# A change to a kernel

A Trainium2 kernel in raw Bass. Each change is traced through the code before it is run; then its result is given, and at the end why.

## The inputs

From the reference program:

~~~python
D_MODEL = 1024
BATCH = 1
SEQ = 512
DEPTH = 2
BLOCK = 128
A_HEADS = 8
A_HEAD_DIM = 64
A_WIDTH = A_HEADS * A_HEAD_DIM
DILATED = ((128, 1), (512, 4), (2048, 16))
B_WIDTH = D_MODEL - A_WIDTH
SCONV_WIDTH = 3
IN_SPLITS = (A_WIDTH, A_WIDTH, A_WIDTH, B_WIDTH, B_WIDTH, B_WIDTH)
IN_WIDTH = sum(IN_SPLITS)
RET_HEADS = 4
RET_KDIM = D_MODEL // RET_HEADS
RET_VDIM = 2 * D_MODEL // RET_HEADS
RET_CHUNK = 128
ROPE_BASE = 10000.0
D_FF = 2816
FFN_CONV_WIDTH = 3
EPS = 1e-6
N_EVEN = (DEPTH + 1) // 2
N_ODD = DEPTH // 2
HEAD_DIM = 64
NSA_HEADS = 8
NSA_KV_HEADS = 2
NSA_GROUP = NSA_HEADS // NSA_KV_HEADS
SB_HEADS = 8
CMP_BLOCK = 32
CMP_STRIDE = 16
SLC_BLOCK = 64
SLC_TOPK = 16
WINDOW = 512
WIN_QBLOCK = 128
SLC_QCHUNK = 64
SB_QBLOCK = 128
CONV_WIDTH = 3
ROPE_THETA = 10000.0
RMS_EPS = 1e-6
NEG_INF = -1e30
FORCE_BONUS = 1e4
NSA_WIDTH = NSA_HEADS * HEAD_DIM
KV_WIDTH = NSA_KV_HEADS * HEAD_DIM
SB_WIDTH = SB_HEADS * HEAD_DIM
IN_WIDTH_2 = sum(IN_SPLITS_2)
def setup_inputs(seed=0):
    out = dict(first_inputs(seed))
    for name, value in second_inputs(seed + 1).items():
        if name != "x":
            out[name + "_2"] = value
    return out
def setup_inputs(seed=0):
    import zlib
    import numpy as np
    out = dict(_drawn_inputs(seed))
    spreads = {}
    factors = {'even_q_gain': 8.0,
     'even_k_gain': 8.0,
     'ret_gn_gain': 5.057,
     'g_pre_mix_2': 2.805,
     'ck_pe_2': 8.0,
     'ck_b1_2': 26.536,
     'cv_pe_2': 8.0,
     'cv_b1_2': 35.29,
     'g_post_mix_2': 3.507,
     'g_pre_ffn_2': 3.097,
     'conv_b_2': 5.909,
     'g_post_ffn_2': 4.352}
    for name, (base, spread) in spreads.items():
        noise = np.random.default_rng([zlib.crc32(name.encode()), seed]).standard_normal(out[name].shape)
        drawn = base * np.exp(spread * noise) if base else spread * noise
        out[name] = jnp.asarray(drawn.astype(out[name].dtype))
    for name, factor in factors.items():
        out[name] = (out[name] * factor).astype(out[name].dtype)
    return out
~~~

## The kernel

This version passes the check below. Parts that the changes do not touch are left out, as marked.

~~~python
import math
from collections import namedtuple
from contextlib import ExitStack
import numpy as np
import concourse.bass as bass
from concourse import mybir
F32 = mybir.dt.float32
F32R = mybir.dt.float32r
I32 = mybir.dt.int32
ALU = mybir.AluOpType
ACT = mybir.ActivationFunctionType
AX = mybir.AxisListType
S = 512
NQ = 4
DT = 8
# ... lines 16 to 41 left out
        self.handle, self.count, self.at = handle, 0, {}
    def tell(self, *events, by=1):
        self.count += by
        for event in events:
            assert self.at.setdefault(event, self.count) == self.count, event
        return self.handle
# ... lines 48 to 50 left out
    def wait_ge(self, flag, event):
        if self.engine is None:
            return
        v = flag.at[event]
        if self.seen.get(id(flag), 0) < v:
            self.seen[id(flag)] = v
            self.engine.wait_ge(flag.handle, v)
# ... lines 58 to 60 left out
class Weights:
    def __init__(self):
        self.units, self.pieces, self.first, self.final, self.raws = [], [], {}, {}, {}
    def unit(self, src, width, piece):
        u = len(self.units)
        self.units.append((src, width, range(len(self.pieces), len(self.pieces) + width // piece if piece else len(self.pieces))))
        if piece:
            self.pieces += [(u, c, piece) for c in range(0, width, piece)]
    def stationary(self, src, u, keys, nk):
        base = len(self.pieces)
        for i in range(len(keys) * nk // 8):
            self.unit(src[u + i], UNIT, HALF)
        for i, k in enumerate(keys):
            self.first[k], self.final[k] = base + i * nk // 4, base + ((i + 1) * nk - 1) // 4
        return u + len(keys) * nk // 8
    def moving(self, src, u, key, n, per):
        self.first[key] = len(self.pieces)
        for k in range(0, DT, per):
            self.unit(src[u + k // per][:, 0:min(per, DT - k) * n], min(per, DT - k) * n, n)
        self.final[key] = len(self.pieces) - 1
    def raw(self, src, key):
        self.raws[key] = len(self.units)
        self.unit(src, UNIT, 0)
    def ahead(self, key):
        return min([self.final[key] + 3] + [self.final["n", l, 7] for l in range(2) if key[:2] == ("n", l)])
def weights(D):
    W = Weights()
# ... lines 88 to 95 stand in the diff
        W.stationary(D[f"w_up{f}"], u, [("up", f, i) for i in range(5, 2 * FT)], DT)
        W.stationary(D[f"w_down{f}"], 0, [("down", f, j) for j in range(DT)], FT)
    ffn(0)
    u = W.stationary(D["w_ret"], 0, [("r", "g")], 32)
    W.moving(D["w_ret_v"], 0, ("rv", 0), 512, 2)
    for h in range(4):
        u = W.stationary(D["w_ret"], u, [("rg", h, m) for m in range(4)], DT)
        if h < 3:
            u = W.stationary(D["w_ret"], u, [("rqk", h + 1, i) for i in range(4)], DT)
            W.moving(D["w_ret_v"], 4 * (h + 1), ("rv", h + 1), 512, 2)
    u = W.stationary(D["w_ret_out"], 0, [("ro", "g")], 48)
    W.stationary(D["w_ret_out"], u, [("ro", j) for j in range(3, DT)], 16)
    ffn(1)
    for l in range(2):
        u = W.stationary(D[f"w_in{l}"], 0, [("n", l, "g")], 40)
        u = W.stationary(D[f"w_in{l}"], u, [("n", l, j) for j in range(5, 8)], DT)
        for i in range(4):
            W.raw(D[f"w1_{l}"][i], ("w1", l, i))
        W.moving(D[f"w_tm{l}"], 0, ("tm", l), 280, 3)
        u = W.stationary(D[f"w_in{l}"], u, [("sb", l, j) for j in range(8)], DT)
        W.moving(D[f"w_sbv{l}"], 0, ("sbv", l), 512, 2)
        W.stationary(D[f"w_in{l}"], u, [("gm", l, j) for j in range(16)], DT)
        W.stationary(D[f"w_proj{l}"], 0, [("y", l, i) for i in range(16)], 4)
        W.stationary(D[f"w_out{l}"], 0, [("wo", l, j) for j in range(DT)], DT)
# ... lines 120 to 122 left out
class Kit:
    def wh(self, p, a, w):
        return self.WH[:, p % SPLIT * HALF + a:p % SPLIT * HALF + a + w]
    def wl(self, p, a, w):
        return self.WL[:, p % SPLIT * HALF + a:p % SPLIT * HALF + a + w]
    def raw(self, p):
        u, c, w = self.W.pieces[p]
        return self.RB[:, u % RING * UNIT + c:u % RING * UNIT + c + w]
    def slot(self, u):
        return self.RB[:, u % RING * UNIT:(u % RING + 1) * UNIT]
    def landed(self, u):
        return (self.F.land0, self.F.land1, self.F.land2, self.F.land3)[u % RING]
# ... lines 135 to 146 left out
    def den(self, t, u, a, n=1):
        at = 128 + 16 * (t % 2) + 4 * a + u
        return self.SM[:, at:at + n]
    def big(self, at, n=S):
        return self.BIG[:, at:at + n]
    def bigr(self, at, n=S):
        return self.BIGR[:, at:at + n]
    def cs(self, name, n=128):
        return self.C[:, CST[name]:CST[name] + n]
    def vec(self, name, i=0):
        return self.VC[:, VEC[name] + i:VEC[name] + i + 1]
    def up(self, i):
        return self.big((2 * FT - 1 - i) * S) if i < 10 else self.tmp(2 * i % 5)
# ... lines 160 to 165 left out
def bc(ap, dims):
    return bass.AP(ap.tensor, ap.offset, [list(ap.ap[0])] + [list(d) for d in dims])
def memory(nc, ctx):
    K = Kit()
    def sb(name, n, dt=F32):
        return ctx.enter_context(nc.sbuf_tensor(name, [128, n], dt))
    K.X = sb("x", DT * S)
    at = nc.sbuf_base
    K.XH = sb("xh", DT * S, F32R)
    K.XM = nc.alloc_sbuf_tensor_at("xm", [128, DT * S], F32, offset=at)
    K.XL = sb("xl", DT * S, F32R)
    K.RB = sb("ring", RING * UNIT)
    K.WH = sb("wh", SPLIT * HALF, F32R)
    K.WL = sb("wl", SPLIT * HALF, F32R)
# ... lines 180 to 186 stand in the diff
    K.ROPE = sb("rope", 2 * S)
    K.RSB = sb("rs", S)
    K.C = sb("cst", NCST)
    K.SM = sb("sm", 256)
    K.VC = sb("vec", NVEC)
    K.BK = [ctx.enter_context(nc.psum_tensor(f"bank{i}", [128, 512], F32)) for i in range(8)]
    K.F = Flags(*[Flag(ctx.enter_context(nc.semaphore(f"s_{name}"))) for name in FLAGS])
    K.place = {}
    B, BR, PP = K.BIG, K.BIGR, K.PP
# ... lines 196 to 202 stand in the diff
    K.RQ = [K.big(16384 + j * S) for j in range(4)]
    K.RV = B[:, 18432:20480]
    K.WT = [K.big(20480 + j * S) for j in range(4)]
    K.cosr, K.sinr = PP[:, 2048:2560], PP[:, 2560:3072]
    K.NQT = [K.big(j * S) for j in range(4)]
    K.KSL, K.KWN, K.KC, K.VCB = K.big(2048), K.big(2560), K.big(3072, 544), K.big(3616, 544)
    K.kcr, K.vcr = (t.rearrange("p (n r) -> p n r", r=16) for t in (K.KC, K.VCB))
    K.TM = K.big(4160, 1120)
    K.tmq = K.TM.rearrange("p (q n) -> p q n", q=NQ)
    K.SBQ = [K.big(5280 + j * S) for j in range(4)]
    K.SBK = [K.big(7328 + j * S) for j in range(4)]
    K.SBV, K.CS = K.big(9376, 2048), K.big(19616, 1024)
    K.GM = [K.big(11424 + j * S) for j in range(16)]
    K.ropes = [K.KC[:, 16:528], *K.NQT, K.KSL, K.KWN]
    K.hid, K.gates = K.big(20640, 128), K.big(20896, 96)
    K.gv = K.gates.rearrange("p (q n) -> p q n", q=NQ)
    K.kcc, K.vcc = K.big(20992, 64), B[0:64, 21056:21184]
    off = {3: 0, 2: 128, 1: 384, 0: 768}
    K.SPB = [K.big(2048 + off[0]), K.big(3328 + off[0]), K.big(20640 + off[0]), K.CS[:, 0:512]]
    K.SPH = [{kt: K.bigr(o + off[kt], S - 128 * kt) for kt in (1, 2, 3)} for o in (2048, 3328, 20640)]
    K.SPH.append({1: K.bigr(20128, 384), 2: K.bigr(4608, 256), 3: K.bigr(20512, 128)})
    K.SPL = [{kt: K.TMPR[:, o + off[kt]:o + off[kt] + S - 128 * kt] for kt in (1, 2, 3)} for o in (0, 768, 1536)]
    K.SPL.append({1: K.bigr(21920, 384), 2: K.TMPR[:, 2304:2560], 3: K.bigr(22304, 128)})
    K.TN = K.bigr(4864, 256)
# ... lines 227 to 229 left out
def even_steps(K):
    out = []
    for j in range(4):
        for qts in ((3,), (2, 0), (1,)):
            pairs = []
            for qt, at in zip(qts, (0, 384)):
                pairs.append([Unit(K.Q[j], K.Q[4 + j], lambda kt, h=2 * j + i: K.VT[:, kt * S + h * 64:kt * S + (h + 1) * 64],
                                   K.DIL, 64 * i, qt, at, ("qk", j), ("qk", 4 + j), ("freed", "e", "v", 3), True, True, None,
                                   None) for i in range(2)])
            out.append(Step(pairs, None, None, ("on", "e", j) if qts == (1,) else None, K.Q[j]))
    return out
def nsa_steps(K, l):
    out = []
    for j in range(4):
        for m, parts in enumerate((((3, 1, 0),), ((3, 2, 0),), ((2, 1, 0), (0, 1, 384)), ((2, 2, 0), (0, 2, 384)),
                                   ((1, 1, 0), (1, 2, 256)))):
            pairs = []
            for qt, br, at in parts:
                pair = []
                for kv in range(2):
                    h, v0 = 4 * kv + j, (br - 1) * 128 + 64 * kv
                    pair.append(Unit(K.NQT[j], (K.KSL, K.KWN)[br - 1], lambda kt, v0=v0: K.TM[:, kt * 280 + v0:kt * 280 + v0 + 64],
                                     K.cs("causal", 512), 64 * kv, qt, at, ("rope", l, 1 + j), ("rope", l, 4 + br),
                                     ("freed", "tm", l, 3), False, br == 2, K.gv[:, qt, 3 * h + br:3 * h + br + 1],
                                     ("gates", l)))
                pairs.append(pair)
            early = 0 if j == 0 and m == 0 else j + 1 if m == 2 and j < 3 else None
            out.append(Step(pairs, early, j if m == 0 else None, ("on", l, j) if m == 4 else None, K.NQT[j]))
    return out
# ... lines 259 to 265 stand in the diff
        ("n", 0): ("g_pre_mix_2", 0), ("f", 2): ("g_pre_ffn_2", 0), ("n", 1): ("g_pre_mix_2", 8), ("f", 3): ("g_pre_ffn_2", 8)}
POOLED = (("f", 2), ("n", 1), ("f", 3))
FUNC = (ACT.Silu, ACT.Silu, ACT.Gelu_apprx_tanh, ACT.Gelu_apprx_tanh)
def taps(K, f, i):
    c = i // 2 + i % 2 * FT
# ... lines 271 to 277 left out
def build(nc, D, out):
    with ExitStack() as ctx:
        K = memory(nc, ctx)
        K.D, K.out, K.W = D, out, weights(D)
# ... lines 282 to 301 left out
def sync_program(e, q, K):
    F, W = K.F, K.W
    e.dma_start(K.x(0), K.D["x"][:, 0:S]).then_inc(F.x0.tell("x", by=16), 16)
    for u, (src, width, pieces) in enumerate(W.units):
        if u >= RING:
            before = W.units[u - RING][2]
            for p in before:
                q.wait_ge(F.hi, ("piece", p))
                q.wait_ge(F.lo, ("piece", p))
            if len(before) == 0:
                q.wait_ge(F.attn, ("unit", u - RING))
        if u == 0:
            e.dma_start(K.slot(u)[:, 0:HALF], src[:, 0:HALF]).then_inc(F.first.tell("first", by=16), 16)
            e.dma_start(K.slot(u)[:, HALF:width], src[:, HALF:width]).then_inc(K.landed(u).tell(("unit", u), by=16), 16)
        else:
            e.dma_start(K.slot(u)[:, 0:width], src).then_inc(K.landed(u).tell(("unit", u), by=16), 16)
        if u == RING - 1:
            e.dma_start(K.VC[:, 8:NVEC], K.D["vec"][:, 8:NVEC]).then_inc(F.vec.tell("vec", by=16), 16)
            e.dma_start(K.C[:, :], K.D["cst"]).then_inc(F.cst.tell("cst", by=16), 16)
            e.dma_start(K.POSI, bass.AP(K.D["pos"].tensor, 0, [[0, 128], [1, S]])).then_inc(F.pos.tell("pos", by=16), 16)
            e.dma_start(K.DIL, K.D["dil"]).then_inc(F.dil.tell("dil", by=16), 16)
# ... lines 323 to 329 left out
    q.wait_ge(F.proj, ("tile", "down", 3, DT - 1))
def tensor_program(e, q, K):
    F, W, BK = K.F, K.W, K.BK
    vacated = {}
    at = [-1, 0]
    turn = [[5, 6, 7], 0]
    def empty(b):
        for flag, event in vacated.get(b, ()):
            q.wait_ge(flag, event)
# ... lines 339 to 342 left out
    def take():
        if at[1] == 0:
            at[0] += 1
        p, c = at[0], at[1]
        at[1] = (at[1] + 1) % 4
        return p, c
    def high(o, p, c, oh, start):
        if c == 0:
            q.wait_ge(F.hi, ("piece", p))
        e.matmul(o, K.wh(p, c * 128, 128), oh, start=start, stop=False, skip_group_check=True)
        if c == 0:
            q.wait_ge(F.lo, ("piece", p))
        e.matmul(o, K.wl(p, c * 128, 128), oh, start=False, stop=False, skip_group_check=True)
    def low(o, p, c, ol, stop, *events):
# ... lines 357 to 359 left out
        if events:
            m.then_inc(F.proj.tell(*events), 1)
# ... lines 362 to 369 left out
    def steps(key, nk, operand, freed, b=None, hooks={}):
        b = next_bank() if b is None else b
        K.place[key] = b
# ... lines 373 to 383 left out
        vacated[b] = [(freed, ("freed", *key))]
# ... lines 385 to 403 left out
    def by_token(key, n, s, flag, hooks={}):
        for k in range(DT):
            at[0] += 1
            p = at[0]
            q.wait_ge(F.hi, ("piece", p))
            q.wait_ge(F.act, ("xh", s, k))
            q.wait_ge(F.dve, ("xl", s, k))
            for i in range(NQ):
                if k == 0:
                    empty(i)
                    vacated[i] = [(flag, ("freed", *key, i))]
                c = slice(k * S + i * 128, k * S + (i + 1) * 128)
                o = BK[i][:, 0:n]
                e.matmul(o, K.XH[:, c], K.wh(p, 0, n), start=k == 0, stop=False)
                e.matmul(o, K.XL[:, c], K.wh(p, 0, n), start=False, stop=False)
                if i == 0:
                    q.wait_ge(F.lo, ("piece", p))
                m = e.matmul(o, K.XH[:, c], K.wl(p, 0, n), start=False, stop=k == DT - 1)
                events = [("tile", *key, i)] if k == DT - 1 else []
                if i == NQ - 1:
                    events.append(("piece", p))
                if events:
                    m.then_inc(F.proj.tell(*events), 1)
            if k in hooks:
                hooks[k]()
    def sums(s, slot, b=2, apart=None):
        q.wait_ge(F.pool if s in POOLED else F.dve, ("sq", s))
        q.wait_ge(F.cst, "cst")
        empty(b)
        vacated[b] = [(F.dve, ("ms", s))]
# ... lines 434 to 445 left out
        vacated[b] = [(freed, event)]
# ... lines 447 to 450 left out
    def norm(s, first=1, second=3):
# ... lines 452 to 458 left out
    def fills(gens):
        gens = list(gens)
        def fill(n):
            while n > 0 and gens:
                try:
                    next(gens[0])
                    n -= 1
                except StopIteration:
                    gens.pop(0)
        return fill
    half = [None]
    def soft(L, steps, fill, upto):
        n = len(steps)
        for t in range(n + 3):
# ... lines 473 to 499 left out
            fill(each // 2)
            if 0 <= t - 3 < n:
                step = steps[t - 3]
# ... lines 503 to 509 left out
                for pair in step.pairs:
                    for kt in range(pair[0].qt + 1):
                        for i, u in enumerate(pair):
# ... lines 513 to 520 left out
    def cmp_turn(l, j):
# ... lines 522 to 524 left out
        empty(b)
        for i in range(NQ):
            c0 = (4 * j + i) * 64
            m = e.transpose(BK[b][0:64, i * 128:(i + 1) * 128], K.CS[:, c0:c0 + 64], K.cs("ident"))
        m.then_inc(F.attn.tell(("ct", l, j)), 1)
        vacated[b] = [(F.act, ("ct", l, j))]
# ... lines 531 to 533 left out
    tile(("e", 3), DT, xn(s), F.dve, norm(s, 2, 4))
    for j in range(3):
        square_sums(j)
    for j in range(4, 8):
        tile(("e", j), DT, xn(s), F.dve)
# ... lines 539 to 559 stand in the diff
        q.wait_ge(F.act, ("oh", "e", k))
        return K.bigr(8192 + k * S)
    def mixed_low(k):
        q.wait_ge(F.dve, ("ol", "e", k))
        return K.bigr(12288 + k * S)
# ... lines 565 to 567 left out
    def hidden(f):
        def oh(k):
            q.wait_ge(F.act, ("hh", f, k))
            return K.bigr(k * S)
        def ol(k):
            q.wait_ge(F.dve, ("hl", f, k))
            return K.bigr((FT + k) * S)
# ... lines 575 to 639 left out
    for l in range(2):
        s = ("n", l)
        def rotated(r):
# ... lines 643 to 645 left out
            e.matmul(BK[b][:, :], K.cs("rot"), K.tmp(2 * r % 4), start=True, stop=True).then_inc(F.attn.tell(("rot", l, r)), 1)
# ... lines 647 to 658 left out
        for i in range(2):
# ... lines 660 to 666 left out
            for part in range(2):
                u = W.raws["w1", l, 2 * i + part]
                q.wait_ge(K.landed(u), ("unit", u))
# ... lines 670 to 675 left out
                m.then_inc(F.attn.tell(("cmp", l, i, part), ("unit", u)), 1)
# ... lines 677 to 712 left out
        fill = fills(steps(("gm", l, j), DT, xn(s), F.dve) for j in range(16))
# ... lines 714 to 766 left out
        vacated[4] = [(F.act, half[0])]
# ... lines 768 to 782 left out
def scalar_program(e, q, K):
    F, W, BK = K.F, K.W, K.BK
    nxt = [0]
    def hi_to(p):
        while nxt[0] <= min(p, len(W.pieces) - 1):
            i = nxt[0]
            nxt[0] += 1
            u, c, w = W.pieces[i]
            if i == 0:
                q.wait_ge(F.first, "first")
            else:
                q.wait_ge(K.landed(u), ("unit", u))
            if i >= SPLIT:
                q.wait_ge(F.proj, ("piece", i - SPLIT))
            e.activation(K.wh(i, 0, w), K.raw(i), ACT.Copy, bias=0.0, scale=1.0).then_inc(F.hi.tell(("piece", i)), 1)
    def hi_for(key):
        hi_to(W.ahead(key))
    def prescale(s, j):
        e.activation(K.xh(j), K.x(j), ACT.Copy, bias=0.0, scale=K.vec(GAIN[s][0], GAIN[s][1] + j)).then_inc(
            F.act.tell(("xh", s, j)), 1)
    def square(s, j, src):
        e.activation(K.tmp(j % 3), src, ACT.Square, bias=0.0, scale=1.0).then_inc(F.act.tell(("sq", s, j)), 1)
    def rs_row(s):
        q.wait_ge(F.stat, ("spread", s))
        e.activation(K.RSB[:, :], BK[3][:, :], ACT.Copy, bias=0.0, scale=1.0).then_inc(F.act.tell(("rs", s)), 1)
# ... lines 808 to 820 left out
    def square_qk(j):
# ... lines 822 to 824 left out
        e.activation(K.tmp(j % 5), K.Q[j], ACT.Square, bias=0.0, scale=1.0).then_inc(F.act.tell(("qksq", j)), 1)
    def by_token(key, n, dst, s, accum=None, hooks={}):
        for k in range(DT):
            hi_to(W.first[key] + k + 3)
            if k in hooks:
                hooks[k]()
        q.wait_ge(F.pool, ("rsn", s))
        for i in range(NQ):
            q.wait_ge(F.proj, ("tile", *key, i))
            if accum is None:
                e.activation(dst(i), BK[i][:, 0:n], ACT.Copy, bias=0.0, scale=K.SM[:, 224 + i:225 + i]).then_inc(
                    F.act.tell(("freed", *key, i)), 1)
            else:
                e.activation(dst(i), BK[i][:, 0:n], ACT.Identity, bias=0.0, scale=K.SM[:, 224 + i:225 + i],
                             accum_out=accum[:, i:i + 1]).then_inc(F.act.tell(("freed", *key, i)), 1)
    def soft(L, steps, after):
        n = len(steps)
        for t in range(n + 3):
            if t < n:
                j = steps[t].early
                if j is not None:
# ... lines 846 to 848 left out
                    e.activation(K.cp(j)[0:64, :], K.bank(("ct", L[1], j))[0:64, :], ACT.Copy, bias=0.0, scale=1.0).then_inc(
# ... lines 850 to 857 left out
            if 0 <= t - 2 < n:
                for i in range(2):
                    w = width(steps[t - 2])
# ... lines 861 to 863 left out
                    e.activation(K.pt(2 * (t - 2) + i)[:, 0:w], BK[2 + i][:, 0:w], ACT.Copy, bias=0.0, scale=1.0).then_inc(
                        F.act.tell(("pt", L, t - 2, i)), 1)
            if 0 <= t - 3 < n and steps[t - 3].done is not None:
                q.wait_ge(F.attn, ("values", L, t - 3))
                e.activation(steps[t - 3].out, BK[4][:, :], ACT.Copy, bias=0.0, scale=1.0).then_inc(
                    F.act.tell(steps[t - 3].done), 1)
    def split(s, srcs, j0):
        for j, (src, flag, event) in enumerate(srcs, j0):
            q.wait_ge(flag, event)
            e.activation(K.xh(j), src, ACT.Copy, bias=0.0, scale=1.0).then_inc(F.act.tell(("xh", s, j)), 1)
    s = ("e",)
    def first_tile(j):
# ... lines 876 to 880 left out
        if j == 0:
            hi_to(0)
        square(s, j, K.x(j))
    e.dma_start(K.VC[:, 0:8], K.D["vec"][:, 0:8]).then_inc(F.gain.tell("gain", by=16), 16)
    for i, (j0, j1) in enumerate(((1, 2), (2, 4), (4, 6), (6, 8))):
        e.dma_start(K.X[:, j0 * S:j1 * S], K.D["x"][:, j0 * S:j1 * S]).then_inc(
# ... lines 887 to 891 left out
    for j in range(3):
        square_qk(j)
    for j in range(3, 8):
        hi_for(("e", j))
        square_qk(j)
# ... lines 897 to 911 stand in the diff
        if t == 13:
            mixed(2)
    q.wait_ge(F.dve, "cos")
    soft(("e", 0), even_steps(K), sconv_to)
    q.wait_ge(F.attn, ("values", ("e", 0), 11))
    e.dma_start(K.PP[:, 0:6 * S], K.D["ret"]).then_inc(F.ret.tell("ret", by=16), 16)
# ... lines 918 to 929 left out
    def ffn(f, late, feed):
        s = ("f", f)
        def begin(i):
# ... lines 933 to 938 left out
            e.activation(K.tmp((2 * i + 1) % 5), K.up(i), ACT.Identity, bias=b, scale=w[2]).then_inc(
                F.act.tell(("tap", f, i)), 1)
        def end(i):
            j, t = i // 2, K.tmp((2 * i + 1) % 5)
            if i % 2 == 0:
                q.wait_ge(F.dve, ("taps", f, i))
                e.activation(t, t, FUNC[f], bias=0.0, scale=1.0).then_inc(F.act.tell(("gate", f, j)), 1)
            else:
                q.wait_ge(F.dve, ("glu", f, j))
                e.activation(K.bigr(j * S), t, ACT.Copy, bias=0.0, scale=1.0).then_inc(F.act.tell(("hh", f, j)), 1)
        group(("up", f, "g"), 5, feed, {} if late else {3: lambda: rs_row(s)})
        p = W.first["up", f, 5]
# ... lines 951 to 980 left out
    def ret_square(h):
        for m in range(4):
            q.wait_ge(F.dve, ("oa", h, m))
            e.activation(K.tmp(1 + m), K.OA[4 * h + m], ACT.Square, bias=0.0, scale=1.0).then_inc(F.act.tell(("rsq", h, m)), 1)
    def ret_out(h, m):
        q.wait_ge(F.dve, ("og", h, m))
        e.activation(K.bigr((4 * h + m) * S), K.tmp(m), ACT.Copy, bias=0.0, scale=1.0).then_inc(
# ... lines 988 to 990 left out
    for h in range(4):
        for m in range(4):
            hi_for(("rg", h, m))
            q.wait_ge(F.dve, ("freed", "rg", h, m))
            e.activation(K.GA[4 * h + m], K.GA[4 * h + m], ACT.Silu, bias=0.0, scale=1.0).then_inc(
# ... lines 996 to 1005 left out
    def post(s, key):
        for j in range(DT):
            hi_for((*key, j))
            q.wait_ge(F.proj, ("tile", *key, j))
# ... lines 1010 to 1020 left out
    for l in range(2):
# ... lines 1022 to 1028 left out
        for i in range(2):
            q.wait_ge(F.attn, ("cmp", l, i, 1))
            e.activation(K.hb(i), BK[i][:, 0:64], ACT.Copy, bias=0.0, scale=1.0).then_inc(F.act.tell(("hb", l, i)), 1)
# ... lines 1032 to 1034 left out
            e.activation(K.hid[:, 64 + 32 * i:95 + 32 * i], K.hid[:, 32 * i:32 * i + 31], ACT.Gelu_apprx_tanh,
                         bias=K.SM[:, 160 + i:161 + i], scale=1.0).then_inc(F.act.tell(("gel", l, i)), 1)
        def compressed():
            for kv in range(2):
# ... lines 1039 to 1041 left out
                e.activation(K.vcc[r, 64 * kv:64 * kv + 64], BK[5 + kv][r, 0:64], ACT.Copy, bias=0.0,
                             scale=1.0).then_inc(F.act.tell(("vcc", l, kv), *([("vcc", l)] if kv else [])), 1)
            q.wait_ge(F.dve, ("zero", l))
            e.activation(K.kcc[0:64, 0:31], BK[4][0:64, 0:31], ACT.Copy, bias=0.0, scale=1.0).then_inc(
                F.act.tell(("kc0", l)), 1)
            e.activation(K.kcc[64:128, 32:63], BK[4][64:128, 0:31], ACT.Copy, bias=0.0, scale=1.0).then_inc(
# ... lines 1048 to 1051 left out
        e.activation(K.gv, K.tmq[:, :, 256:280], ACT.Exp, bias=0.0, scale=-1.0).then_inc(F.act.tell(("gexp", l)), 1)
        q.wait_ge(F.dve, ("csub", l))
        c2d = bc(K.CS, [[32, 32], [1, 31]])
        e.activation(c2d, c2d, ACT.Exp, bias=0.0, scale=1.0).then_inc(F.act.tell(("cexp", l)), 1)
# ... lines 1056 to 1063 left out
        e.activation(K.TN, K.C[:, CST["tri"]:CST["tri"] + 256], ACT.Copy, bias=0.0, scale=1.0).then_inc(F.act.tell(("tn", l)), 1)
        for t in range(18):
            pair = (2 * t, 2 * t + 1)
            kt = 3 - t % 4
            if t < 16:
                if t and (t - 1) % 4 < 3:
                    for n in (2 * t - 2, 2 * t - 1):
# ... lines 1071 to 1074 left out
                        e.activation(K.SPH[m % 4][kt1], K.pr(n)[:, 0:S - kt1 * 128], ACT.Copy, bias=0.0, scale=1.0).then_inc(
                            F.act.tell(("sph", l, n)), 1)
                for n in pair:
                    a = K.pr(n)[:, 0:S - kt * 128]
                    q.wait_ge(F.dve, ("zmin", l, n))
                    e.activation(a, a, ACT.Exp, bias=0.0, scale=1.0).then_inc(F.act.tell(("zexp", l, n)), 1)
                for n in pair:
                    a = K.pr(n)[:, 0:S - kt * 128]
                    q.wait_ge(F.act, ("zexp", l, n))
                    e.activation(a, a, ACT.Ln, bias=K.cs("ones", 1), scale=1.0).then_inc(F.act.tell(("zln", l, n)), 1)
            merge_to(fill_nsa(22) + 4 * (t + 1))
            if 0 <= t - 1 < 16:
                for n in (2 * t - 2, 2 * t - 1):
# ... lines 1088 to 1091 left out
                    e.activation(K.pt(n)[:, 0:w], BK[n % 4][:, 0:w], ACT.Exp, bias=0.0, scale=1.0).then_inc(
                        F.act.tell(("w", l, n)), 1)
            if t == 17:
                q.wait_ge(F.proj, ("tile", "gm", l, 15))
                split(("y", l), [(K.NQT[j], F.act, ("on", l, j)) for j in range(4)], 0)
            if 0 <= t - 2 < 16 and (t - 2) % 4 == 3:
                j = (t - 2) // 4
                q.wait_ge(F.attn, ("pv", l, 2 * t - 3))
                e.activation(K.SBQ[j], BK[4][:, :], ACT.Copy, bias=0.0, scale=1.0).then_inc(F.act.tell(("os", l, j)), 1)
        split(("y", l), [(K.SBQ[j], F.act, ("os", l, j)) for j in range(4)], 4)
        for m in range(DT):
            for i in range(2):
                q.wait_ge(F.dve, ("freed", "gm", l, m + 8 * i))
                e.activation(K.GM[m + 8 * i], K.GM[m + 8 * i], ACT.Sigmoid, bias=0.0, scale=1.0).then_inc(
# ... lines 1106 to 1108 left out
            e.activation(K.bigr(m * S), K.GM[m], ACT.Copy, bias=0.0, scale=1.0).then_inc(F.act.tell(("yh", l, m)), 1)
# ... lines 1110 to 1112 left out
def vector_program(e, q, K):
    F, W, BK = K.F, K.W, K.BK
    nxt = [0]
    def lo_to(p):
        while nxt[0] <= min(p, len(W.pieces) - 1):
            i = nxt[0]
            nxt[0] += 1
            w = W.pieces[i][2]
            q.wait_ge(F.hi, ("piece", i))
            e.tensor_tensor(K.wl(i, 0, w), K.raw(i), K.wh(i, 0, w).bitcast(F32), ALU.subtract).then_inc(
                F.lo.tell(("piece", i)), 1)
    def lo_for(key):
        lo_to(W.ahead(key))
    def prescale(s, j):
        q.wait_ge(F.act, ("xh", s, j))
        e.scalar_tensor_tensor(out=K.xl(j), in0=K.x(j), scalar=K.vec(GAIN[s][0], GAIN[s][1] + j),
                               in1=K.xh(j).bitcast(F32), op0=ALU.mult, op1=ALU.subtract).then_inc(
# ... lines 1130 to 1136 left out
    def mean_square(s, n, b=2, width=NQ):
        q.wait_ge(F.stat, ("sums", s))
        e.tensor_scalar(K.SM[:, 0:width], BK[b][:, 0:width], 1.0 / n, EPS, ALU.mult, ALU.add).then_inc(
# ... lines 1140 to 1156 left out
    def times_rs(dst, key, s, *events):
        q.wait_ge(F.proj, ("tile", *key))
        q.wait_ge(F.act, ("rs", s))
        e.tensor_tensor(dst, K.bank(key)[:, :], K.RSB[:, :], ALU.mult).then_inc(F.dve.tell(("freed", *key), *events), 1)
    def by_token(key, hooks={}):
        for k in range(DT):
            lo_to(W.first[key] + k + 3)
            if k in hooks:
                hooks[k]()
# ... lines 1166 to 1196 left out
    def split(s, srcs, j0):
        for j, src in enumerate(srcs, j0):
            q.wait_ge(F.act, ("xh", s, j))
            e.tensor_tensor(K.xl(j), src, K.xh(j).bitcast(F32), ALU.subtract).then_inc(F.dve.tell(("xl", s, j)), 1)
    s = ("e",)
    def first_tile(j):
        if j == 0:
            lo_to(0)
# ... lines 1205 to 1207 left out
    def qk_tile(j):
# ... lines 1209 to 1211 left out
        times_rs(K.Q[j], key, s, ("qkraw", j))
# ... lines 1213 to 1224 left out
    e.tensor_scalar(T0, T0, K.cs("invf", 1), None, ALU.mult).then_inc(F.dve.tell("a1"), 1)
# ... lines 1226 to 1228 left out
    e.tensor_scalar(T1, T1, 12582912.0, None, ALU.subtract).then_inc(F.dve.tell("a3"), 1)
    c1 = 6.28125
    c2 = float(np.float32(np.round((2 * math.pi - c1) * 2 ** 21) / 2 ** 21))
    for i, c in enumerate((c1, c2, 2 * math.pi - c1 - c2)):
# ... lines 1233 to 1236 left out
    e.tensor_scalar(T0, T0, 3.1415925, -3.1415925, ALU.min, ALU.max).then_inc(F.dve.tell("angle"), 1)
    q.wait_ge(F.act, "half sin")
    e.tensor_tensor(T2, T2, T2, ALU.mult).then_inc(F.dve.tell("sin2"), 1)
    q.wait_ge(F.dve, "sin2")
    e.tensor_scalar(K.ROPE[:, 0:S], T2, -2.0, 1.0, ALU.mult, ALU.add).then_inc(F.dve.tell("cos"), 1)
# ... lines 1242 to 1252 stand in the diff
        c, t = K.tmp(2 * j % 4), K.tmp((2 * j + 1) % 4)
        w = [K.vec("sconv", 3 * j + n) for n in range(3)]
        key = ("ec", f)
        if part == 0:
            times_rs(c, key, s, ("c0", j))
            q.wait_ge(F.dve, ("c0", j))
            e.tensor_tensor(c, c, K.RSB[:, :], ALU.mult).then_inc(F.dve.tell(("c1", j)), 1)
        elif part == 1:
            q.wait_ge(F.proj, ("tile", *key))
# ... lines 1262 to 1271 left out
        else:
            q.wait_ge(F.dve, ("t2", j))
            e.tensor_tensor(t, t, K.RSB[:, :], ALU.mult).then_inc(F.dve.tell(("t3", j)), 1)
            q.wait_ge(F.proj, ("tile", *key))
# ... lines 1276 to 1278 left out
    def mixed(k):
        q.wait_ge(F.act, ("oh", "e", k))
        e.tensor_tensor(K.bigr(12288 + k * S), K.Q[k - 4] if k >= 4 else K.BT[k], K.bigr(8192 + k * S).bitcast(F32),
                        ALU.subtract).then_inc(F.dve.tell(("ol", "e", k)), 1)
    def sconv_to(t):
        steps = fill_even(min(t, 14))
        while done[0] < steps // 8:
# ... lines 1286 to 1292 stand in the diff
        if t == 14:
            mixed(2)
    q.wait_ge(F.act, "half sin")
    q.wait_ge(F.dil, "dil")
    soft(("e", 0), even_steps(K), sconv_to)
    for k in range(3, DT):
        mixed(k)
    def residual(key, s):
        for j in range(DT):
# ... lines 1302 to 1304 left out
            q.wait_ge(F.proj, ("tile", *at))
# ... lines 1306 to 1311 left out
    def ffn(f, late, feed):
# ... lines 1313 to 1335 left out
        def rest(j):
            q.wait_ge(F.act, ("hh", f, j))
            e.tensor_tensor(K.bigr((FT + j) * S), K.tmp((4 * j + 3) % 5), K.bigr(j * S).bitcast(F32), ALU.subtract).then_inc(
# ... lines 1339 to 1377 left out
    def rotate(h, which):
        keys = [("r", "g", 2 * which + i) if h == 0 else ("rqk", h, 2 * which + i) for i in range(2)]
        for i in range(2):
            q.wait_ge(F.proj, ("tile", *keys[i]))
# ... lines 1382 to 1392 left out
    def centre(h):
        for i in range(NQ):
            q.wait_ge(F.act, ("freed", "rv", h, i))
            e.tensor_scalar(K.SM[:, 148 + i:149 + i], K.SM[:, 144 + i:145 + i], -1.0 / 512, None, ALU.mult).then_inc(
# ... lines 1397 to 1399 left out
            e.tensor_scalar(v, v, K.SM[:, 148 + i:149 + i], None, ALU.add).then_inc(F.dve.tell(("rvc", h, i)), 1)
# ... lines 1401 to 1411 left out
    def ret_low(h, m):
        n = 4 * h + m
        q.wait_ge(F.act, ("oh", n))
        e.tensor_tensor(K.bigr(8192 + n * S), K.tmp(m), K.bigr(n * S).bitcast(F32), ALU.subtract).then_inc(
# ... lines 1416 to 1424 left out
    e.tensor_tensor(K.cosr, K.cosr, K.RSB[:, :], ALU.mult).then_inc(F.dve.tell("cosr"), 1)
    e.tensor_tensor(K.sinr, K.sinr, K.RSB[:, :], ALU.mult).then_inc(F.dve.tell("sinr"), 1)
# ... lines 1427 to 1486 left out
    for l in range(2):
        s = ("n", l)
        q.wait_ge(F.proj, ("tile", "down", 1 + l, DT - 1))
# ... lines 1490 to 1516 left out
        for i in range(2):
            hb, bias = K.hb(i), K.SM[:, 160 + i:161 + i]
            q.wait_ge(F.act, ("hb", l, i))
            e.tensor_tensor(bias, hb[:, 0:1], hb[:, 63:64], ALU.add).then_inc(F.dve.tell(("hbias", l, i)), 1)
            q.wait_ge(F.dve, ("hbias", l, i))
            e.tensor_tensor(bias, bias, K.vec("b1", 2 * l + i), ALU.add).then_inc(F.dve.tell(("hbias1", l, i)), 1)
# ... lines 1523 to 1530 left out
        e.memset(bc(K.CS[:, 31:32], [[32, 32], [1, 1]]), 0.0).then_inc(F.dve.tell(("zero", l)), 1)
# ... lines 1532 to 1539 left out
        for b in range(2):
# ... lines 1541 to 1546 left out
            m.then_inc(F.dve.tell(("cs", l, b)), 1)
# ... lines 1548 to 1550 left out
        q.wait_ge(F.dve, ("cs", l, 1))
        e.tensor_reduce(cm, call, AX.X, ALU.max).then_inc(F.dve.tell(("cmax", l)), 1)
        q.wait_ge(F.dve, ("cmax", l))
        e.tensor_tensor(call, call, cmb, ALU.subtract).then_inc(F.dve.tell(("csub", l)), 1)
# ... lines 1555 to 1577 left out
        for j in range(8):
            key = ("sb", l, j)
            lo_for(key)
            if j < 4:
                q.wait_ge(F.proj, ("tile", *key))
# ... lines 1583 to 1588 left out
        def merge_to(steps):
            steps = min(128, steps)
# ... lines 1591 to 1597 left out
        for t in range(18):
            if t < 16:
# ... lines 1600 to 1607 left out
                if t and (t - 1) % 4 < 3:
                    for n in (2 * t - 2, 2 * t - 1):
                        kt1, m1 = 3 - n % 8 // 2, (n // 8 * 2 + n % 2) % 4
                        q.wait_ge(F.act, ("sph", l, n))
                        e.tensor_tensor(K.SPL[m1][kt1], K.pr(n)[:, 0:S - kt1 * 128], K.SPH[m1][kt1].bitcast(F32),
                                        ALU.subtract).then_inc(F.dve.tell(("spl", l, n)), 1)
# ... lines 1614 to 1623 left out
        for m in range(DT):
            lo_for(("y", l, 2 * m))
            for i in range(2):
# ... lines 1627 to 1629 left out
                q.wait_ge(F.proj, ("tile", *key))
# ... lines 1631 to 1635 left out
            e.tensor_tensor(K.bigr((8 + m) * S), K.GM[m], K.bigr(m * S).bitcast(F32), ALU.subtract).then_inc(
# ... lines 1637 to 1652 left out
def gpsimd_program(e, q, K):
    F = K.F
    def root(s, at, width=NQ):
        q.wait_ge(F.dve, ("ms", s))
        q.wait_ge(F.cst, "cst")
        e.tensor_tensor(K.SM[:, at:at + width], K.SM[:, 0:width], K.cs("mhalf", width), ALU.pow).then_inc(
# ... lines 1659 to 1662 left out
    e.tensor_tensor(K.SM[:, 64:128], K.SM[:, 0:64], K.cs("mhalf", 64), ALU.pow).then_inc(F.pool.tell("qkrs"), 1)
# ... lines 1664 to 1722 left out
def constants():
# ... lines 1724 to 1728 left out
    put("ident", np.eye(128))
# ... lines 1730 to 1756 left out
    ang = inv[:, None] * np.arange(512, dtype=np.float32)[None, :]
    ret[:, 2048:2560] = np.cos(ang.astype(np.float64))
    ret[:, 2560:3072] = np.sin(ang.astype(np.float64))
    inv = (np.float32(10000.0) ** (-np.arange(32, dtype=np.float32) / np.float32(32))).astype(np.float32)
    put("invf", np.tile(inv, 4)[:, None])
# ... lines 1762 to 1768 stand in the diff
    t = w.reshape(k // 128, 128, m // 128, 128).transpose(2, 0, 1, 3)
    if order is not None:
        t = t[order]
    t = np.concatenate([t[:head].transpose(1, 0, 2, 3).reshape(-1, 128, 128), t[head:].reshape(-1, 128, 128)])
# ... lines 1773 to 1785 left out
def kernel(**inputs):
# ... lines 1787 to 1789 left out
    cst, sel, dil, ret = constants()
    arr = {"cst": cst, "sel": sel[None], "dil": dil, "ret": ret}
# ... lines 1792 to 1794 left out
    def put(name, x, at=0):
# ... lines 1796 to 1802 left out
    for l in range(2):
# ... lines 1804 to 1806 left out
        for i, c in enumerate(("k", "v")):
# ... lines 1808 to 1810 left out
    put("q_gain", np.tile(a["even_q_gain"][0], 2)[:, None])
    put("k_gain", np.tile(a["even_k_gain"][0], 2)[:, None])
# ... lines 1813 to 1816 left out
    arr["w_even"] = tiles(w, order, 3)
# ... lines 1818 to 1852 left out
    arrays, D = {}, {}
    for name, x in arr.items():
        x = np.ascontiguousarray(x)
        arrays[f"in_{name}"] = x
        D[name] = nc.dram_tensor(f"in_{name}", x.shape, mybir.dt.from_np(x.dtype), kind="ExternalInput").ap()
# ... lines 1858 to 1862 left out
~~~

## The check

Each version is built for the chip and then run in the instruction-level simulator with its race detector on. The run must end, and the outputs must be finite and agree with the reference within bounds. A version can fail by a data race, a semaphore race, a deadlock, NaN or inf, wrong values, a read of memory that it has not written, or a refusal by the build. The simulator fills memory that was never written with NaN and refuses most reads of bytes that still belong to an earlier tile. The race detector takes semaphore waits and drains, with what follows from them, as order. Queue order serves between TensorE's matmuls and transposes, except in the row-tile case below; on another engine it does not order a compute instruction's write after an earlier compute instruction's read, whatever the distance. It also counts as data races, when nothing orders them, two engines on one PSUM bank and 32-partition quadrant, reads included; two matmuls from different row tiles of one tiling mode into one bank and quadrant; and two Pool instructions in which different Q7 cores both read or both write the same 16 partitions, the cores being counted from each operand's start partition. A wait on an engine's compute instruction covers its earlier compute instructions. Most reads of SBUF or PSUM bytes last written under another tensor's name are refused, padding included.

## Change 1, to the kernel above

~~~diff
--- before.py
+++ after.py
@@ -88,8 +88,9 @@
     u = W.stationary(D["w_even"], 0, [("e", "g")], 24)
     u = W.stationary(D["w_even"], u, [("e", j) for j in range(3, 8)], DT)
     W.moving(D["w_even_v"], 0, ("e", "v"), 512, 2)
-    W.raw(D["sel"][0], "sel")
-    W.stationary(D["w_even"], u, [("ec", j) for j in range(12)], DT)
+    u = W.stationary(D["w_even"], u, [("ec", 0)], DT)
+    W.stationary(D["sel"], 0, ["sel"], DT)
+    W.stationary(D["w_even"], u, [("ec", j) for j in range(1, 12)], DT)
     W.stationary(D["w_even_out"], 0, [("eo", j) for j in range(DT)], DT)
     def ffn(f):
         u = W.stationary(D[f"w_up{f}"], 0, [("up", f, "g")], 40)
@@ -180,7 +181,9 @@
     at = nc.sbuf_base
     K.BIG = sb("big", 22528)
     K.BIGR = nc.alloc_sbuf_tensor_at("bigr", [128, 22528], F32R, offset=at)
+    at = nc.sbuf_base
     K.PP = sb("pp", 10 * S)
+    PPR = nc.alloc_sbuf_tensor_at("ppr", [128, 10 * S], F32R, offset=at)
     at = nc.sbuf_base
     K.TMP = sb("tmp", 5 * S)
     K.TMPR = nc.alloc_sbuf_tensor_at("tmpr", [128, 5 * S], F32R, offset=at)
@@ -196,7 +199,8 @@
     K.Q = [K.big(j * S) for j in range(8)]
     K.VT = B[:, 4096:6144]
     K.BT = [K.big(6144 + j * S) for j in range(4)]
-    K.DIL, K.RT = K.big(20640), B[0:16, 21152:21664]
+    K.DIL, K.RT = K.big(20640), K.bigr(21152)
+    K.HL = PPR[:, 2048:2240]
     K.POSI = PP[:, 0:S].bitcast(I32)
     K.GA = [K.big(j * S) for j in range(16)]
     K.OA = [K.big(8192 + j * S) for j in range(16)]
@@ -259,7 +263,7 @@
 def width(step):
     return sum((pair[0].qt + 1) * 128 for pair in step.pairs)
 def fill_even(t):
-    return 6 * (t + 1) + min(t + 4, 6)
+    return 8 + 88 * (t + 1) // 15
 def fill_nsa(t):
     return 2 * (t + 1) + (t + 1) // 2
 GAIN = {("e",): ("even_norm", 0), ("f", 0): ("ffn_norm", 0), ("r",): ("odd_norm", 0), ("f", 1): ("ffn_norm", 8),
@@ -539,21 +543,27 @@
         square_sums(j - 1)
     turn[0] = [5, 6, 7]
     by_token(("e", "v"), 512, s, F.act, {1: lambda: square_sums(7)})
-    q.wait_ge(F.pool, "qkrs")
+    q.wait_ge(F.dve, "qklow")
     for i in range(NQ):
-        m = e.transpose(BK[4][0:16, i * 128:(i + 1) * 128], K.SM[:, 64 + 16 * i:80 + 16 * i], K.cs("ident"))
+        m = e.transpose(BK[4][0:48, i * 128:(i + 1) * 128], K.HL[:, 48 * i:48 * i + 48].bitcast(F32), K.cs("ident"))
     m.then_inc(F.attn.tell("qkrow"), 1)
     fill = fills(steps(("ec", i), DT, xn(s), F.dve) for i in range(12))
-    fill(3)
-    u = W.raws["sel"]
-    q.wait_ge(K.landed(u), ("unit", u))
+    fill(8)
     q.wait_ge(F.act, "qkrow")
-    for j in range(8):
-        empty(j % 2)
-        m = e.matmul(BK[j % 2][:, :], K.slot(u)[0:16, j * 128:(j + 1) * 128], K.RT, start=True, stop=True)
-        m.then_inc(F.attn.tell(("sel", j), *([("unit", u)] if j == 7 else [])), 1)
-        vacated[j % 2] = [(F.dve, ("qk", j))]
+    for n, j in enumerate((0, 4, 1, 5, 2, 6, 3, 7)):
+        b = n % 4
+        empty(b)
+        p, c = take()
+        if c == 0:
+            q.wait_ge(F.hi, ("piece", p))
+        m = e.matmul(BK[b][:, :], K.wh(p, c * 128, 128), K.RT, start=True, stop=True)
+        if c == 3:
+            m.then_inc(F.proj.tell(("piece", p), ("sel", j)), 1)
+        else:
+            m.then_inc(F.proj.tell(("sel", j)), 1)
+        vacated[b] = [(F.dve, ("qk", j))]
     half[0] = "qkrow"
+    vacated[4] = []
     soft(("e", 0), even_steps(K), fill, fill_even)
     vacated[4] = [(F.act, half[0])]
     def mixed(k):
@@ -897,15 +907,22 @@
     q.wait_ge(F.dve, "angle")
     e.activation(K.ROPE[:, S:2 * S], K.PP[:, S:2 * S], ACT.Sin, bias=0.0, scale=1.0).then_inc(F.act.tell("sin"), 1)
     e.activation(K.PP[:, 3 * S:4 * S], K.PP[:, S:2 * S], ACT.Sin, bias=0.0, scale=0.5).then_inc(F.act.tell("half sin"), 1)
-    by_token(("e", "v"), 512, lambda i: K.VT[:, i * S:(i + 1) * S], s)
+    def qk_high():
+        q.wait_ge(F.pool, "qkrs")
+        q.wait_ge(F.dve, "qkzero")
+        e.activation(bc(K.HL, [[48, 4], [1, 16]]), bc(K.SM[:, 64:128], [[16, 4], [1, 16]]), ACT.Copy, bias=0.0,
+                     scale=1.0).then_inc(F.act.tell("qkhigh"), 1)
+    by_token(("e", "v"), 512, lambda i: K.VT[:, i * S:(i + 1) * S], s, None, {6: qk_high})
+    hi_to(W.first["e", "v"] + DT + 2)
     q.wait_ge(F.attn, "qkrow")
-    e.activation(K.RT, BK[4][0:16, :], ACT.Copy, bias=0.0, scale=1.0).then_inc(F.act.tell("qkrow"), 1)
+    e.activation(K.RT[0:48, :], BK[4][0:48, :], ACT.Copy, bias=0.0, scale=1.0).then_inc(F.act.tell("qkrow"), 1)
+    hi_to(W.final["sel"] + 3)
     def mixed(k):
         q.wait_ge(F.act if k >= 4 else F.dve, ("on", "e", k - 4) if k >= 4 else ("bt", k))
         e.activation(K.bigr(8192 + k * S), K.Q[k - 4] if k >= 4 else K.BT[k], ACT.Copy, bias=0.0, scale=1.0).then_inc(
             F.act.tell(("oh", "e", k)), 1)
     def sconv_to(t):
-        hi_to(W.first["ec", 0] + (fill_even(min(t, 14)) - 1) // 4 + 3)
+        hi_to(W.first["sel"] + (fill_even(min(t, 14)) - 1) // 4 + 3)
         if t == 12:
             mixed(0)
             mixed(1)
@@ -1242,11 +1259,18 @@
     lo_to(W.first["e", "v"] + 1 + 3)
     q.wait_ge(F.stat, ("qksq", 7))
     e.tensor_scalar(K.SM[:, 0:64], BK[4][:, 0:64], 1.0 / 64, EPS, ALU.mult, ALU.add).then_inc(F.dve.tell("qkms"), 1)
-    by_token(("e", "v"))
+    e.tensor_scalar(K.RT, K.RSB[:, :], 0.0, None, ALU.mult).then_inc(F.dve.tell("qkrt"), 1)
+    e.tensor_scalar(K.HL, K.RSB[:, 0:192], 0.0, None, ALU.mult).then_inc(F.dve.tell("qkzero"), 1)
+    def qk_low():
+        q.wait_ge(F.act, "qkhigh")
+        e.tensor_tensor(bc(K.HL[:, 32:192], [[48, 4], [1, 16]]), bc(K.SM[:, 64:128], [[16, 4], [1, 16]]),
+                        bc(K.HL.bitcast(F32), [[48, 4], [1, 16]]), ALU.subtract).then_inc(F.dve.tell("qklow"), 1)
+    by_token(("e", "v"), {6: qk_low})
+    lo_to(W.final["sel"] + 2)
     q.wait_ge(F.vec, "vec")
-    for j in range(8):
-        q.wait_ge(F.attn, ("sel", j))
-        e.scalar_tensor_tensor(out=K.Q[j], in0=K.Q[j], scalar=K.vec("q_gain" if j < 4 else "k_gain"), in1=BK[j % 2][:, :],
+    for n, j in enumerate((0, 4, 1, 5, 2, 6, 3, 7)):
+        q.wait_ge(F.proj, ("sel", j))
+        e.scalar_tensor_tensor(out=K.Q[j], in0=K.Q[j], scalar=K.vec("q_gain" if j < 4 else "k_gain"), in1=BK[n % 4][:, :],
                                op0=ALU.mult, op1=ALU.mult).then_inc(F.dve.tell(("qk", j)), 1)
     def sconv(f):
         j, part = f // 3, f % 3
@@ -1286,7 +1310,7 @@
             lo_to(W.final["ec", done[0]] + 3)
             sconv(done[0])
             done[0] += 1
-        lo_to(W.first["ec", 0] + (steps - 1) // 4 + 3)
+        lo_to(W.first["sel"] + (steps - 1) // 4 + 3)
         if t == 13:
             mixed(0)
             mixed(1)
@@ -1762,7 +1786,7 @@
     sel = np.zeros((128, 1024), np.float32)
     for j in range(8):
         for i in range(128):
-            sel[2 * j + i // 64, j * 128 + i] = 1
+            sel[[2 * j + i // 64, 32 + 2 * j + i // 64], (0, 2, 4, 6, 1, 3, 5, 7)[j] * 128 + i] = 1
     return c, sel, dil.astype(np.float32), ret
 def tiles(w, order=None, head=0):
     k, m = w.shape
~~~

### Trace

1. The hunks.
- weights: "sel" becomes a stationary unit of 2 pieces, placed between ("ec", 0) and ("ec", 1..11).
- memory: `PPR`, an F32R alias of "pp". `K.RT` becomes `bigr(21152)`, 128 partitions under the name "bigr". `K.HL = PPR[:, 2048:2240]`.
- `fill_even`: 8 + 88(t+1)//15.
- Tensor: waits on "qklow", transposes HL into BK[4][0:48], `fill(8)`, eight sel matmuls into BK[0..3] told on F.proj, `vacated[4] = []`.
- Scalar: `qk_high` hook at k=6, two `hi_to`, copy into RT[0:48], `sconv_to` based on first["sel"].
- Vector: zero RT and HL, `qk_low` hook at k=6, `lo_to(final["sel"]+2)`, gain multiply from BK[n%4].
- constants: ones in rows 2j+i//64 and 32+2j+i//64, column blocks permuted.

2. Pieces. `stationary` with one key and nk=8 makes one unit with 2 pieces, since `take` gives 4 columns of 128 per piece. With V = first["e","v"], the v pieces are V..V+7, ec0 is V+8..V+9, sel is V+10..V+11 and ec1 starts at V+12. RING is 4, from `landed`. SPLIT is not printed.

3. Arithmetic of sel. At n=0..7 the matmul uses column block n, and j runs 0,4,1,5,2,6,3,7. The constant puts j at block (0,2,4,6,1,3,5,7)[j]: j=0→0, j=4→1, j=1→2, j=5→3, j=7→7. These match. HL block i holds hi in columns 0:16, zeros in 16:32 and lo in 32:48 (`K.HL[:, 32:192]` with step 48; the last index is 32+144+15=191). After the transpose, rows 0..15 are hi and rows 32..47 are lo, and sel sums them. Rows 48..127 of RT are RSB×0 and meet zero weights. RSB was already read by `times_rs`, so it is finite.

4. Does `take` line up? `fill(8)` runs 8 `next` calls on ec0. The new fill_even(14)=96=12×8 and Vector's `steps // 8` imply 8 yields per tile. The old value was 90+6=96, so the totals agree. The body of `steps` is left out. ec0 takes 8 columns, which leaves at[1]=0, and sel begins on V+10. `("piece", p)` is told at c==3 for both sel pieces.

5. WH reuse. The sel matmuls never wait on F.lo for their pieces. Does the `hi_to` write of piece p+SPLIT into the same `wh` slot race with Vector's `lo_to(p)`, which reads `K.wh(p)`? That write waits on `F.proj ("piece", p)`.
- For V+10: it is told at n=3. `empty(b)` there waits only on the v "freed" events from Act, or nothing from Vector after "qklow".
- For V+11: it is told at n=7. `empty(3)` waits on ("qk", 5) from Vector, which follows `lo_to(final["sel"]+2)`. This piece is covered.
- Back to V+10: Vector's `by_token` calls `lo_to(V+k+3)`. At k=6 it reaches V+9 and then runs `qk_low`. Piece V+10 is handled at k=7, after "qklow".
- Tensor waits on F.lo up to V+9 in ec0. Nothing it waits on before n=3 covers lo(V+10).

6. Which piece overwrites that slot, and when? Scalar after "qkrow" runs `hi_to(final["sel"]+3)` = V+14. With SPLIT=4 this is (V+10)+4, the same slot. The value of SPLIT is tested against the passing lookahead. `ahead` = final+3 is issued before waiting on the tile `key`. With SPLIT=4, piece final+3 waits on proj piece final−1, which is consistent. Vector's choice of `final["sel"]+2` before the "qk" loop also fits SPLIT=4: lo(V+14) would be safe, but lo of V+15 would need proj(V+11), which needs "qk". V+13 waits on proj(V+9), and V+14 waits on proj(V+10).

7. Is hi(V+14) ordered after lo(V+10)? Scalar's waits in `hi_to` are `landed(u)` and `F.proj ("piece", i - SPLIT)`.
- Piece V+14 lies in the ec2 unit. Counting units, with the v units at a..a+3: ec0 is a+4, sel a+5, ec1 a+6, ec2 a+7.
- The DMA for a+7 waits on hi and lo of unit a+3, that is pieces V+6 and V+7. That does not cover V+10.
- The other Scalar waits from `by_token` on are "qkrs" and ("rsn", s) on Pool, the proj tiles, attn "qkrow" (after "qklow", which covers lo up to V+9) and "qkzero".
- proj(V+10) follows ec0's waits. These are F.lo V+8 and V+9, and xl waits already met.
- No printed wait leads to lo(V+10). If SPLIT=4, the Scalar write to wh slot (V+10)%4 is unordered against Vector's read of it.

8. Larger SPLIT. With SPLIT=5, V+15 overwrites the slot in `sconv_to(0)`: first["sel"]+(13−1)//4+3 = V+16. Whether earlier waits in Scalar's `soft` reach Vector's "qk" is in lines left out. V+15 also sits in unit a+7, so `landed` gives no cover. With SPLIT≥6, unit a+8 waits on lo of ec0 only. From SPLIT=8, unit a+9 waits on lo of sel and closes the gap. Memory bounds SPLIT per partition. In KiB: X, XH and XL take 48, RB 16, BIG 88, PP 20, TMP 10, ROPE 4, RSB 2 and SM 1, which totals 189, plus C and VC. WH plus WL cost 4×SPLIT KiB. SPLIT=4 brings the sum to 205 before the constants, and 5 brings it to 209. SPLIT is likely 4. The `hi_to(k+3)` lookahead in `by_token` fits 4.

9. Correction to step 5 for the order of `hi_to(V+14)`. It must be checked whether Tensor's n=0..3 `empty` could wait on Vector. vacated[0..3] were set in `by_token` with flag F.act, as ("freed","e","v",i), which is Scalar only. `next_bank` for ec0 uses banks 5..7, and its `empty` waits on earlier ("freed","e",j) events on Vector, which precede `by_token`. The gap stays open. The WL write for V+14 comes later on Vector. That write is unrelated to the finding.

10. Remaining places.
- HL zeroing writes PP 2048:2240, which is slice 4S. The angle code uses PP 0..4S as printed. T0..T2 are not printed.
- `qk_high` waits on "qkzero", which follows "qkrt" on Vector, so the RT[0:48] write is ordered after the zeroing.
- `qk_low` reads SM[64:128] behind "qkhigh", which follows "qkrs".
- The BK[4] transpose comes after "qklow", which follows "qkms".
- Deadlock check: Scalar at k=6 needs "qkrs", which needs "qkms", and that precedes Vector's `by_token`. `hi_to(V+10)` needs proj(V+6), whose lo is reached at Vector k=3. No cycle appears.
- The F32R operands into the sel matmul are written by engines under F32R names. The transpose reads HL bitcast to F32 under "ppr".
- The sel unit's ring slot is released through the hi and lo waits in `sync_program`.

11. Weighing. The values, indices and deadlock checks close. One fault remains. The sel matmul tells ("piece", V+10) without waiting on F.lo. Scalar's `hi_to(W.final["sel"] + 3)` then overwrites wh slot (V+10)%4 with no semaphore chain from Vector's `lo_to` read of that slot. The finding rests on SPLIT=4, which is inferred from the lookahead, and the missing order holds on every schedule. The forecast is a data race on WH.

Verdict before the run: it fails with a data race (chance of passing: 17 in 100).

### Result

The version failed with a data race.

~~~text
RaceCondition: Single-core race (core 0)
WRITE(wh) without proper synchronization with prior op READ(wh) which is DVE instruction #65, but this WRITE is only synchronized with DVE instructions through #64.
Prior Instruction I-7333 : DVE TensorTensor wait:S[s_hi]>=27 out=[dt.float32r@wl_set+1024:[[2048, 128], [1, 512]]] in=[dt.float32@ring_set+1024:[[4096, 128], [1, 512]], dt.float32@wh_set+1024:[[2048, 128], [1, 512]]] op=AluOpType.subtract  update:S[s_lo]++1
Current Instruction I-2588 : ACT Activation wait:S[s_proj]>=35 out=[dt.float32r@wh_set+1024:[[2048, 128], [1, 512]]] in=[dt.float32@ring_set+3072:[[4096, 128], [1, 512]], 0, 1, 0] func=ActivationFunctionType.Copy  update:S[s_hi]++1
~~~

## Trying a fix

Steps 5 to 7 found this. `s_hi>=27` marks DVE reading `wh` at 1024 for piece V+10, index 26 with V=16. ACT's `s_proj>=35` write at 1024 is V+14; row 2048 confirms SPLIT 4. Tensor must wait on `F.lo` before telling each sel piece.

~~~diff
--- before.py
+++ after.py
@@ -557,4 +557,6 @@
         if c == 0:
             q.wait_ge(F.hi, ("piece", p))
+        if c == 0:
+            q.wait_ge(F.lo, ("piece", p))
         m = e.matmul(BK[b][:, :], K.wh(p, c * 128, 128), K.RT, start=True, stop=True)
         if c == 3:
~~~

Each sel piece is told only after Vector's subtract on it, so the `hi_to` writes of V+14 and V+15 follow those reads. The new risk is a cycle. Vector reaches lo(V+10) at k=7 and lo(V+11) before its first ("sel", j) wait, and these need only proj(V+6) and proj(V+7); none appears. The left-out bodies of `soft` and `steps`, and the scratch at `PP` 2048, may still hide a second fault. Chance of passing: 77 in 100.

The patched version passed the check.

The run confirms that the `F.lo` wait cures the fault for the check without a deadlock; the patched version was not run on a chip. At c == 0 it gives up overlap of the first piece's first three sel matmuls with Vector's split; c == 3 would do. In the forecast, "these need only proj(V+6) and proj(V+7)" is false: Scalar issues those `hi` pieces after "qkrs" and "qkzero", and V+11's after `F.attn` "qkrow" too.

## Why change 1 failed

The rule comes from the code. `hi_to` guards slot reuse only with `q.wait_ge(F.proj, ("piece", i - SPLIT))`, so TensorE may tell a piece only after Vector has read it. In the passing kernel `high` and `by_token` wait on `F.lo` first, and sel was raw, outside the split ring.

By the printed code a chip would likely be unharmed (not run). The racing read feeds only `K.wl` of sel's first piece, which the sel matmuls never read, and `lo_to` rewrites that slot before the `F.lo` wait in `high` passes.

On a chip. Only the checker objects to this; by the code and the pages no harm to the result on a chip follows (not run).

The trace in hindsight. Step 7 decided it, after steps 5 and 6 named the pair, and these three hold. Step 8's space total assumed the unprinted UNIT and HALF; the message confirms 4. Steps 4, 5 and 9 leaned on the left-out bodies of `steps` and `next_bank`, and the offsets in the message bear out the piece count. Step 10's open doubt over T0..T2 is settled for the simulator, since the patched version keeps those lines. The trace did not note that the raced result, `K.wl` of sel's first piece, is never read.

To carry over. When a new consumer takes slots from a ring and signals their release, list every reader of the slot and check that the release follows each one, or that the slot's next writer is ordered after that reader by another wait. A consumer that skips an operand it does not need, here the low half, also drops the wait that ordered that operand's producer before the slot's reuse.
